# A change to a kernel

A Trainium2 kernel in raw Bass. Each change is traced through the code before it is run; then its result is given, and at the end why.

## The inputs

From the reference program:

~~~python
D_MODEL = 1024
BATCH = 1
SEQ = 256
DEPTH = 2
N_META = 16
D_RNN = D_MODEL
LRU_HEADS = 16
LRU_HEAD_DIM = D_RNN // LRU_HEADS
CONV_A = 4
LRU_C = 8.0
D_CONV = D_MODEL
CONV_B = 3
N_GROUPS = 4
EXPERTS_PER_GROUP = 8
N_EXPERTS = N_GROUPS * EXPERTS_PER_GROUP
TOP_K = 2
D_EXPERT = D_MODEL // 2
BLK = 128
N_MIXERS = 2
N_A_LAYERS = (DEPTH + 1) // 2
N_B_LAYERS = DEPTH // 2
ALPHA = (2.0 * DEPTH) ** 0.25
BETA = (8.0 * DEPTH) ** -0.25
LN_EPS = 1e-5
SSM_GROUP = 16
N_GROUPS_2 = D_MODEL // SSM_GROUP
SSM_STATE = 64
DT_MIN = 1e-3
DT_MAX = 1e-1
N_HEADS = 8
QK_NOPE = 128
QK_ROPE = 64
V_HEAD = 128
Q_LORA = 384
KV_LORA = 256
ROPE_THETA = 10000.0
Q_BLOCK = 128
SM_SCALE = (QK_NOPE + QK_ROPE) ** -0.5
NEG_INF = -1e30
D_FF = 4 * D_MODEL
N_A_LAYERS_2 = DEPTH // 2
N_B_LAYERS_2 = DEPTH - N_A_LAYERS_2
DN_ALPHA = (2 * DEPTH) ** 0.25
DN_BETA = (8 * DEPTH) ** -0.25
RMS_EPS = 1e-6
_drawn_inputs = setup_inputs
def setup_inputs(seed=0):
    out = dict(first_inputs(seed))
    for name, value in second_inputs(seed + 1).items():
        if name != "x":
            out[name + "_2"] = value
    return out
def setup_inputs(seed=0):
    import zlib
    import numpy as np
    out = dict(_drawn_inputs(seed))
    spreads = {}
    factors = {'lru_conv_b': 3.752,
     'lru_b_a': 8.0,
     'lru_b_i': 8.0,
     'moe_b_group': 8.0,
     'moe_b_expert': 7.02,
     'ssm_lam_re_2': 64.0,
     'ssm_lam_im_2': 45.768,
     'ssm_log_dt_2': 46.848,
     'ssm_b_re_2': 63.936,
     'ssm_b_im_2': 64.0,
     'ssm_c_re_2': 64.0,
     'ssm_c_im_2': 64.0,
     'kv_norm_g_2': 8.0,
     'q_norm_g_2': 8.0}
    for name, (base, spread) in spreads.items():
        noise = np.random.default_rng([zlib.crc32(name.encode()), seed]).standard_normal(out[name].shape)
        drawn = base * np.exp(spread * noise) if base else spread * noise
        out[name] = __import__('jax').numpy.asarray(drawn.astype(out[name].dtype))
    for name, factor in factors.items():
        out[name] = (out[name] * factor).astype(out[name].dtype)
    return out
~~~

## The kernel

This version passes the check below. Parts that the changes do not touch are left out, as marked.

~~~python
from contextlib import ExitStack
import math
import numpy as np
import concourse.bass as bass
from concourse import mybir
F32 = mybir.dt.float32
I32 = mybir.dt.int32
U32 = mybir.dt.uint32
ALU = mybir.AluOpType
ACT = mybir.ActivationFunctionType
AX = mybir.AxisListType
P = 128
D = 1024
DC = D // P
NMETA = 16
SEQ = 256
T = NMETA + SEQ
BLOCKS = [(0, NMETA), (NMETA, P), (NMETA + P, P)]
# ... lines 19 to 22 left out
NE = NG * EPG
DE = D // 2
CAP = 32
# ... lines 26 to 39 left out
NCH = SEQ // CHUNK
# ... lines 41 to 47 left out
HEADS, NOPE, ROPE, VH = 8, 128, 64, 128
QL, KVL = 384, 256
SM_SCALE = (NOPE + ROPE) ** -0.5
DFF = 4 * D
NPAIR = DFF // P // 2
BIG = 1.0e30
# ... lines 54 to 59 left out
def first_and_second_block(nc, a, out):
    tab_dram = nc.dram_tensor("s5_tables", [3, P, SLOT], F32).ap()
    ctx = ExitStack()
    with ctx:
        def sb(name, shape, dt=F32):
# ... lines 65 to 70 left out
        def share(kind, counts):
            total = 0
            for name, n in counts:
                shared[name], base[name] = kind, total
                total += n
        for kind in ("var", "sd", "normed"):
            share(kind, [(f"{n}_{kind}", len(b)) for n, b in ln_blocks.items()])
        for kind in ("turned", "hT"):
            share(kind, [(f"x_{kind}", 6)] + [(f"{n}_{kind}", 2 * len(b)) for n, b in ln_blocks.items()])
        share("mixed", [(f"{n}_mixed", len(b)) for n, b in ln_blocks.items() if n.startswith("mix")])
        share("piece", [(f"{n}_piece", 7 if n.startswith("mlp") else 1) for n in ln_blocks if not n.startswith("ffn")])
        share("products", [(f"{n}_products", 7) for n in ("s5", "mlp0", "mla", "mlp1")])
        share("sums", [(f"{n}_sums", k) for n, k in (("s5", 2), ("mlp0", 8), ("mla", 2), ("mlp1", 8))])
        for kind in ("gate_up", "silu", "hidT_ready", "down", "y_ready", "weights_in_slots", "combined"):
            share(kind, [(f"{kind}{l}", NE * (1 + (kind == "gate_up"))) for l in range(2)])
        share("one_hots", [(f"one_hots{l}", NGRP + 1) for l in range(2)])
        share("rows_picked", [(f"rows_picked{l}", NE) for l in range(2)])
        share("xT_ready", [(f"xT_ready{l}", NE + 1) for l in range(2)])
        for kind in ("logits", "choice", "ranks", "totals", "glog", "gexp", "vdiff", "vexp", "choices_ready",
                     "choices_turned", "choices_flat", "choices_spread", "spread_out", "rounds_known"):
            share(kind, [(f"{kind}{l}", 2 if kind in ("choice", "ranks") else 1) for l in range(2)])
        share("masked", [(f"masked{l}", 3 - l) for l in range(2)])
# ... lines 93 to 99 stand in the diff
        share("act_constants", [("lam_exp", 1), ("b_kept", 1), ("p_dt", 1), ("p_tanh", 1), ("p_sin", 4), ("rot_abs", 1), ("rot_ready", 3), ("s5_u_act", 2), ("glu_sig", 4), ("a_tab", 3),
                                ("latent_rms", 2), ("ckvT", 1), ("cqT_a", 2), ("cqT", 1)])
        share("pe_constants", [("par_turned", 1), ("mix0_left_mixed", 1), ("first_picked0", 1), ("gate_half0", 1), ("prep_turned", 23),
                               ("meta_combined", 1), ("mix1_left_mixed", 1), ("first_picked1", 1), ("gate_half1", 1), ("s5_spread", 2), ("s5_back", 2), ("ckv_turned", 1),
                               ("cq_turned", 1), ("qr_turned", 2), ("kr_turned", 1)])
        share("evacuated", [("lru_evac", 16), ("sc_copied", 12), ("s5_g", 2), ("glu_copied", GLU_UNITS)])
        share("left_ready", [("lru_z", 8), ("sc_z", 8), ("s5_y", 8), ("glu_done", 8), ("oT", 8)])
        share("meta_by_dve", [("meta_sum", 1), ("meta_square", 1), ("meta_normed", 1)])
        share("left_normed", [(f"{n}_left", 1) for n in ("mix0", "ffn0", "mix1", "ffn1", "mlp1")])
        share("taken", [("ffn0_taken", 2), ("ffn1_taken", 2)])
        share("gated", [("lru_conv", 8), ("sc_joined", 12), ("s5_rotated", DC), ("glu_joined", GLU_UNITS)])
        share("projected", [("lru_proj", 16), ("sc_unit", 12), ("glu_proj", 8)])
        share("projected_2", [("lru_gated", 8), ("s5_bu", DC), ("scores", 2 * HEADS)])
        share("projected_3", [("s5_summed", DC), ("weighed", HEADS)])
        sems = {}
        def S(name):
            name = shared.get(name, name)
            if name not in sems:
                sems[name] = nc.alloc_semaphore(name)
            return sems[name]
        def nth(name, count):
            return S(name), base.get(name, 0) + count
# ... lines 122 to 130 left out
        before = sb("before", [P, P])
# ... lines 132 to 151 left out
        ps = ctx.enter_context(nc.psum_tensor("ps", [P, 8, 512], F32))
# ... lines 153 to 183 left out
        for i, (n, c0) in enumerate((("lru_x0", D), ("lru_x1", D + 512), ("lru_y0", 0), ("lru_y1", 512))):
# ... lines 185 to 193 left out
        for hf in range(2):
            for i, (n, c0) in enumerate((("cg", D), ("v", 2 * D), ("bg", 0))):
# ... lines 196 to 219 left out
        place, turn, at = {}, {}, 0
# ... lines 221 to 224 left out
        def place_experts(l):
            six = [(at + j) % NSLOT for j in range(6)]
            sets = []
            for b in range(2):
# ... lines 229 to 231 left out
                sets.append({k: s[j] for j, k in enumerate(expert_order[l, b])})
# ... lines 233 to 243 left out
        for name, _, over in plan:
            if name.startswith("experts"):
                place_experts(int(name[-1]))
                at += NSLOT // 2
            else:
                s = at % NSLOT
# ... lines 250 to 252 left out
                at += 1
# ... lines 254 to 259 left out
        def region(start, *shape):
            n = 1
            for x in shape:
                n *= x
            v = work[:, start:start + n]
            if len(shape) == 2:
                return v.rearrange("p (a b) -> p a b", a=shape[0])
            if len(shape) == 3:
                return v.rearrange("p (a b c) -> p a b c", a=shape[0], b=shape[1])
            return v
        pair_bank = ((2, 6), (3, 7), (4, 0), (5, 1))
        def pair_part(j, first, n=1):
            bank, at = next((pair_bank[j % 4][i], row.index(first)) for i, row in enumerate(((2, 6, 1, 3), (4, 5, 7))) if first in row)
            return ps[:, bank, P * at:P * at + P * n]
# ... lines 274 to 276 left out
        def first_sums(p_):
            at = (2048, 5120)[p_] if p_ < 2 else 8192 + 4096 * (p_ % 2)
            return [region(at + 1024 * i, 4, 2, P) for i in range(3)]
# ... lines 280 to 296 left out
        def places_of(n, j):
# ... lines 298 to 307 left out
            return [work[:, at:at + 1024] for at in w], work[:, t:t + 1024]
# ... lines 309 to 331 left out
        TC = SEQ + CONV_B - 1
        HC = TC // 2
# ... lines 334 to 336 left out
        sc_a = region(0, 2, SEQ)
        sc_z = region(1300, DC, SEQ)
        sc_tok = [hT[:, :, NMETA - CONV_B + 1 + HC * b:NMETA - CONV_B + 1 + HC * b + HC] for b in range(2)]
        sc_s1, sc_s2, sc_s4 = (multi[:, 4 * HC * i:4 * HC * i + 4 * HC].rearrange("p (k n) -> p k n", k=4) for i in range(3))
        sc_s3 = sc_tok[1][:, 0:4]
# ... lines 342 to 347 left out
        def sc_sums(u):
            if u == 0:
                places = [work[:, 1812 + 512 * i:2324 + 512 * i] for i in range(3)]
            elif u % 2:
# ... lines 352 to 355 left out
        def sc_part(u, first, n=1):
# ... lines 357 to 359 left out
            at = HC * ((2, 6, 1) if first in (2, 6, 1) else (4, 5, 7)).index(first)
            return ps[:, bank, at:at + n * HC]
        def sc_factors(u, i):
            t1, t2, t4 = sc_sums(u)
            b11, t3, b21, b22 = sc_blocks(u)
            return {1: (b11, sc_tok[0][:, 0:4]), 2: (b21, sc_tok[0][:, 4:8]), 3: (b22, sc_s4), 4: (t4, sc_tok[1][:, 4:8]),
                    5: (t1, sc_s1), 6: (t2, sc_s2), 7: (t3, sc_s3)}[i]
# ... lines 367 to 411 left out
        s5_g = region(4096, DC, SEQ)
        s5_y = region(12288, DC, SEQ)
# ... lines 414 to 416 left out
        glu_val = [region(10752 + 512 * b, 2, SEQ) for b in range(2)]
        glu_gate = [region(11776, 2, SEQ), tmp_a[:, 512:1024].rearrange("p (e n) -> p e n", e=2)]
# ... lines 419 to 425 left out
        def glu_sums(u):
            at = (0, 1536, 6144, 7680)[u % 4]
            return [region(at + 512 * i, 4, P) for i in range(3)]
        def glu_factors(u, i):
            t1, t2, t4 = glu_sums(u)
            b11, t3, b21, b22 = glu_blocks(u)
            return {1: (b11, glu_tok[0][:, 0:4]), 2: (b21, glu_tok[0][:, 4:8]), 3: (b22, glu_s4), 4: (t4, glu_tok[1][:, 4:8]),
                    5: (t1, glu_s1), 6: (t2, glu_s2), 7: (t3, glu_s3)}[i]
        ff = region(0, DFF // P, SEQ)
        qnT = region(0, HEADS, SEQ)
        knT = region(2048, HEADS, SEQ)
        val = region(4096, 2, HEADS * VH)
        qrT = region(6144, HEADS // 2, SEQ)
        krT = region(7168, SEQ)
# ... lines 440 to 448 stand in the diff
        ckvT = region(10880, KVL // P, SEQ)
        cqT = region(11392, QL // P, SEQ)
        cos_t = region(12160, 2, ROPE // 2)
        sin_t = region(12224, 2, ROPE // 2)
        ang = region(12288, 2, ROPE // 2)
        angk = region(12352, 2, ROPE // 2)
        qr_in = region(12416, HEADS, ROPE)
        qr_rot = region(12928, HEADS, ROPE)
        prob = [region(13568 + 256 * b, SEQ) for b in range(2)] + [region(12416 + 256 * b, SEQ) for b in range(2)]
        probT = [region(14080 + 256 * b, 2, P) for b in range(2)]
        sq_sum = region(14592, 64)
# ... lines 460 to 479 left out
        def _(sp):
# ... lines 481 to 483 left out
            def load_experts(l, name):
                w = {"gate": a["moe_w_gate"][l], "up": a["moe_w_up"][l], "down": a["moe_w_down"][l]}
                def load(e, kind):
# ... lines 487 to 493 left out
                    elif kind == "down":
# ... lines 495 to 527 left out
                for e in range(2, NE):
                    if e != EXTRA:
                        for kind in ("gate", "up", "down"):
                            if (e, kind) == (EARLY, "down"):
                                load(AHEAD, kind)
                            elif (e, kind) != (AHEAD, "down"):
# ... lines 534 to 561 left out
            for i, w in enumerate((a["lru_w_a"][0], a["lru_w_i"][0])):
# ... lines 563 to 581 left out
            for h, signal in enumerate((nth("mlp1_left", 1), nth("mlp1_normed", 2))):
                sp.wait_ge(*signal)
                c = slice(512 * h, 512 * h + 512)
                sp.dma_start(out[0, P:SEQ, c], hres[:, 2, c]).then_inc(S("stored"), 16)
            sp.wait_ge(*nth("stored", 48))
        @block.gpsimd
        def _(pool):
            step = [0]
            def link(ins):
                step[0] += 1
                ins.then_inc(S("pool_step"), 1)
                pool.wait_ge(*nth("pool_step", step[0]))
            link(nc.gpsimd.memset(ones[:, :], 1.0))
            nc.gpsimd.affine_select(out=before[:, :], in_=ones[:, :], compare_op=ALU.is_gt, fill=0.0,
# ... lines 596 to 625 left out
            def load_s5():
                for i, src in enumerate((a["ssm_lam_re_2"][0], a["ssm_lam_im_2"][0])):
                    pool.dma_start(pre[0:SG, i, :], src).then_inc(S("s5_loaded"), 16)
                pool.dma_start(pre[0:SG, 2, 0:1], a["ssm_log_dt_2"][0].rearrange("(g o) -> g o", o=1)).then_inc(S("s5_loaded"), 16)
                for i, src in enumerate((a["ssm_b_re_2"][0], a["ssm_b_im_2"][0])):
                    pool.dma_start(raw_b[:, i], src).then_inc(S("s5_loaded"), 16)
                for i, src in enumerate((a["ssm_c_re_2"][0], a["ssm_c_im_2"][0])):
                    pool.dma_start(s5_c[:, i], src.rearrange("(m q) c p -> (q c) m p", q=8)).then_inc(S("s5_loaded"), 16)
            broadcast_rows("mix0")
            pool.wait_ge(*nth("down0", EXTRA + 1))
            broadcast_rows("ffn0")
            load_s5()
            def sc_differences(u):
                b11, b12, b21, b22 = sc_blocks(u)
                t1, t2, t4 = sc_sums(u)
# ... lines 641 to 648 stand in the diff
                    link(nc.gpsimd.tensor_tensor(t1, b12, b11, ALU.subtract))
                    link(nc.gpsimd.tensor_tensor(t2, b22, t1, ALU.subtract))
                    nc.gpsimd.tensor_tensor(t4, b21, t2, ALU.subtract)
                else:
                    nc.gpsimd.tensor_tensor(t1, b12, b11, ALU.subtract).then_inc(S("sc_diff"), 1)
                nc.gpsimd.tensor_tensor(b12, b22, b12, ALU.subtract).then_inc(S("sc_diff"), 1)
            sc_differences(0)
            sc_differences(1)
            pool.wait_ge(*nth("maps_ready", 1))
            for t, (at_, n) in enumerate(((13124, 2048), (4884, SLOT), (8980, SLOT))):
# ... lines 659 to 698 left out
        def _(pe):
            def transposes(n, blocks, hold, only=None, bank=0, left=None, between=None):
                for i, b in enumerate(blocks):
# ... lines 702 to 706 left out
                    elif hold:
# ... lines 708 to 728 left out
            def project_part(name, c, bank, at, t0, n):
                w = slot_view(name, DC, 512)
                for k in range(DC):
                    mm = pe.matmul(ps[:, bank, at:at + n], w[:, k, P * c:P * c + P], hT[:, k, t0:t0 + n],
# ... lines 733 to 780 left out
            def rows_by_products(n, ready, first=4, order=((1, 0), (2, 0), (1, 1), (2, 1), (6, 0), (5, 0), (6, 1), (5, 1))):
                for i, j in order + ((3, 0), (3, 1), (7, 0), (7, 1), (4, 0), (4, 1)):
# ... lines 783 to 792 left out
                    elif i == 7:
# ... lines 794 to 806 left out
            def pair(g):
# ... lines 808 to 817 left out
            def dispatch(blocks, bank):
                for k in range(DC):
                    at = CAP * k
                    for i, b in enumerate(blocks):
                        m = BLOCKS[b][1]
                        mm = pe.matmul(ps[:, bank, at:at + CAP], hres[0:m, b, k:D:DC],
                                       one_hot[0:m, i, 0:CAP], start=(i == 0), stop=(i == len(blocks) - 1), skip_group_check=True)
                return mm
            def pick_rows(l, blocks, e):
                for i, b in enumerate(blocks):
# ... lines 828 to 833 left out
            def combine_rows(l, w, y, first):
                for b in (1, 2):
                    t0 = BLOCKS[b][0] - (0 if l == 0 else NMETA)
                    for q in range(4):
                        r = slice(32 * q, 32 * q + 32)
                        mm = pe.matmul(ps[:, q, SEQ * (b - 1):SEQ * b], w[r, t0:t0 + P], y[r, :],
# ... lines 840 to 846 left out
            def s5_turns(n):
# ... lines 848 to 854 left out
                elif n <= 4:
# ... lines 856 to 861 left out
                elif n <= 6:
# ... lines 863 to 866 left out
                elif n <= 8:
# ... lines 868 to 872 left out
                elif n == 9:
                    pe.wait_ge(*nth("s5_same", 1))
                    mm = pe.matmul(ps[:, 6, 0:ST], spread_ch, skip_in, start=True, stop=True)
                elif n <= 11:
# ... lines 877 to 881 left out
                elif n <= 14:
# ... lines 883 to 890 left out
            def keep_busy(n):
                for _ in range(n):
                    pe.matmul(ps[:, 5, 0:288], before[:, :], w_route[:, 1, :, :].rearrange("p k n -> p (k n)"), start=True, stop=True)
            def moe(l):
# ... lines 895 to 922 left out
                def running_ranks(out_, o, w):
                    for d_ in range(nb):
                        mm = pe.matmul(out_[:, w * d_:w * nb], (before if d_ == 0 else ones)[:, :], o[:, 0:w * (nb - d_)],
                                       start=(d_ == 0), stop=(d_ == nb - 1), skip_group_check=True)
# ... lines 927 to 931 left out
                for h in range(2):
                    for i, b in enumerate(blocks):
# ... lines 934 to 947 left out
                def turn_choices():
                    pe.wait_ge(*nth(f"choices_ready{l}", 1))
                    pe.wait_ge(*nth(f"rounds_known{l}", 1))
                    for i, b in enumerate(blocks):
                        m = BLOCKS[b][1]
                        at = BLOCKS[b][0] - (0 if l == 0 else NMETA)
                        mm = pe.transpose(ps[0:4, 7, at:at + m], choices[0:m, i, :], ident[0:m, 0:m])
                    mm.then_inc(S(f"choices_turned{l}"), 1)
                def spread_choices():
                    nt = T if l == 0 else SEQ
# ... lines 958 to 961 left out
                def keep_rows(b):
                    for q in range(4):
                        pe.matmul(ps[:, q, SEQ * (b - 1):SEQ * b], alphas, hres[:, b, 2 * P * q:2 * P * q + 2 * P],
                                  start=False, stop=False, skip_group_check=True)
                def weigh_in(e):
# ... lines 967 to 972 left out
                    elif l == 0:
# ... lines 974 to 977 left out
                for e in range(NE):
# ... lines 979 to 987 left out
                    else:
                        pe.wait_ge(loaded[gate_], (expert_turn[l, e, "gate"] + 1) * 16)
                        gu = pair(gate_)
# ... lines 991 to 999 left out
                    elif e not in (EARLY, NE - 1):
# ... lines 1001 to 1032 left out
                    elif e == EXTRA:
# ... lines 1034 to 1061 left out
                with pe.If(rounds > 1):
                    pe.wait_ge(*nth(f"y_ready{l}", NE))
                    with pe.Fori(1, rounds) as r:
                        with pe.Fori(0, NE) as e:
# ... lines 1066 to 1070 left out
                            gate_up(xT[0], 4, pair(0)).then_inc(S(f"more_gate_up{l}"), 1)
# ... lines 1072 to 1084 left out
            def lru_gates(m):
# ... lines 1086 to 1088 left out
                for i in range(2):
                    for j in range(2):
                        h = slice(64 * j, 64 * j + 64)
# ... lines 1092 to 1150 left out
            def sc_product(u, i):
                w, x = sc_factors(u, i)
                for k in range(4):
                    mm = pe.matmul(sc_part(u, i), w[:, k, :], x[:, k, :], start=(k == 0), stop=(k == 3), skip_group_check=True)
                return mm
            def sc_rest(u, products):
                for i in products:
                    if i == 3 and u >= 1:
                        pe.wait_ge(*nth("sc_copied", u))
                    mm = sc_product(u, i)
                mm.then_inc(S("sc_unit"), 1)
# ... lines 1162 to 1169 left out
            pe.wait_ge(*nth("ffn0_hT", 2))
            pe.wait_ge(*nth("meta_normed", 1))
            for u in range(3):
                slot_wait(pe, f"sc_{('cg', 'v', 'bg')[u]}0")
                if u == 1:
                    pe.wait_ge(*nth("ffn0_taken", 2))
                for i in (1, 2):
                    sc_product(u, i)
            transposes("ffn0", [1, 2], "ffn0_normed", bank=6, only=1)
            pe.wait_ge(*nth("ffn0_hT", 4))
# ... lines 1180 to 1188 stand in the diff
                if u % 6 < 3:
                    slot_wait(pe, f"sc_{('cg', 'v', 'bg')[u % 3]}{u // 6}")
                pe.wait_ge(*nth("sc_joined", u - 2))
                for i in (1, 2):
                    sc_product(u, i)
                sc_weights_wait(u)
                sc_rest(u, (6, 5, 7, 4, 3))
            pe.wait_ge(*nth("sc_joined", SC_UNITS - 2))
            rows_out("mix1", [1, 2], ["sc_out0", "sc_out1"], sc_z, NMETA, "sc_z")
            moe(1)
# ... lines 1199 to 1201 left out
            halves = (slice(0, 64), slice(64, 128))
            def s5_inputs(i):
                pe.wait_ge(*nth("ffn1_hT", 2 * i + 2))
                for k in range(CHUNK):
                    for q in range(4):
                        r = slice(32 * q, 32 * q + 32)
                        mm = pe.matmul(ps[:, 4 * i + q, 0:SEQ].rearrange("p (m c) -> p m c", m=DC), pick_ch[r, k, :],
# ... lines 1209 to 1229 left out
            def s5_far(g):
# ... lines 1231 to 1233 left out
                for t in range(4):
                    s = 4 * g + t
                    for term, (i, q) in enumerate(((0, q1[:, 0]), (1, q1[:, 1]), (0, q2[:, 1]), (1, q2[:, 0]))):
# ... lines 1237 to 1240 left out
            def s5_back(h):
# ... lines 1242 to 1246 left out
                for k in range(CHUNK):
                    for q in range(4):
                        mm = pe.matmul(ps[32 * q:32 * q + 32, bank + k // 2, SEQ * (k % 2):SEQ * (k % 2) + SEQ].rearrange("p (m c) -> p m c", m=4),
# ... lines 1250 to 1288 left out
            pe.wait_ge(*nth("glu_tokens", 1))
# ... lines 1290 to 1306 left out
            def ff_first(layer, before_):
# ... lines 1308 to 1318 left out
                pe.wait_ge(*nth(f"ff_tokens{layer}", 1))
# ... lines 1320 to 1378 left out
            wkv = slot_view("kv_b", 2, HEADS * (NOPE + VH)).rearrange("p k (h n) -> p k h n", h=HEADS)
            for h in range(HEADS):
                for k in range(2):
                    mm = pe.matmul(ps[:, 2 + h // 2, SEQ * (h % 2):SEQ * (h % 2) + SEQ], wkv[:, k, h, 0:NOPE], ckvT[:, k, :],
# ... lines 1383 to 1424 left out
            for h in range(HEADS):
                name = f"q_b{h // 4}"
                if h == HEADS - 2:
                    rope_turned()
                w = slot_view(name, 3, 768).rearrange("p k (h n) -> p k h n", h=4)
                if h % 2 == 0:
                    pe.wait_ge(*nth("keys_out", h // 2 + 1))
                for k in range(3):
                    mm = pe.matmul(ps[:, 2 + h // 2, SEQ * (h % 2):SEQ * (h % 2) + SEQ], w[:, k, h % 4, 0:NOPE], cqT[:, k, :],
                                   start=(k == 0), stop=(k == 2), skip_group_check=True)
                if h % 2:
                    mm.then_inc(S("queries"), 1)
# ... lines 1437 to 1444 stand in the diff
                              skip_group_check=True)
                for i in range(2):
                    r = slice(64 * i, 64 * i + 64)
                    pe.matmul(score_part(u + i, n), qrT[r, h // 2, P * b:P * b + P], krT[r, 0:n], start=False, stop=True,
                              skip_group_check=True).then_inc(S("scores"), 1)
            def turn(u):
                b = head_and_block(u)[1]
                pe.wait_ge(*nth("prob_normed", u + 1))
                if u >= 2:
                    pe.wait_ge(*nth("probT", u - 1))
                for c in range(b + 1):
                    mm = pe.transpose(ps[:, 4 + u % 2, P * c:P * c + P], prob[u % 4][:, P * c:P * c + P], ident[:, :])
                mm.then_inc(S("prob_turned"), 1)
            def weigh(u):
                h, b = head_and_block(u)
                pe.wait_ge(*nth("probT", u + 1))
                if h >= 2 and b == 0:
                    pe.wait_ge(*nth("oT", h - 1))
                for c in range(b + 1):
                    mm = pe.matmul(ps[:, 6 + h % 2, P * b:P * b + P], val[:, c, VH * h:VH * h + VH], probT[u % 2][:, c, :],
# ... lines 1465 to 1475 stand in the diff
            mlp(1, "mla")
        @block.scalar
        def _(act):
            A = nc.scalar.activation
            step = [0]
            def link(ins):
                step[0] += 1
                ins.then_inc(S("act_step"), 1)
                act.wait_ge(*nth("act_step", step[0]))
            def meta_sd():
                act.wait_ge(*nth("meta_squared", 1))
                A(meta_acc[:, 2, :], ps[:, 5, 0:NTAIL], ACT.Sqrt, scale=1.0 / D, bias=eps_t[:, 0:1]).then_inc(S("meta_sd"), 1)
            def evac_turned(n, blocks, bank=0, only=None, between=None):
                for i, b in enumerate(blocks):
# ... lines 1490 to 1503 left out
            def deviations(n, only=None):
                for i, b in enumerate(ln_blocks[n]):
# ... lines 1506 to 1509 left out
                    A(mean_var[0:m, i, 2:3], mean_var[0:m, i, 1:2], ACT.Sqrt, bias=eps_t[0:m, 0:1]).then_inc(S(f"{n}_sd"), 1)
            def s5_constants(e):
                if e == 8:
                    act.wait_ge(*nth("s5_loaded", 16 * 7))
                    A(raw_b[:, 2], raw_b[:, 0], ACT.Copy).then_inc(S("b_kept"), 1)
                    A(pre[0:SG, 2, 1:2], pre[0:SG, 2, 0:1], ACT.Exp).then_inc(S("p_dt"), 1)
# ... lines 1516 to 1518 left out
                    A(pre[0:SG, 8, :], pre[0:SG, 7, :], ACT.Sin, scale=0.5).then_inc(S("p_sin"), 1)
# ... lines 1520 to 1522 left out
                    A(pre[0:SG, 10, :], pre[0:SG, 10, :], ACT.Sin, scale=-1.0, bias=eps_t[0:SG, 1:2]).then_inc(S("p_sin"), 1)
                for n in TURNS_AT.get(e, ()):
# ... lines 1525 to 1528 left out
                    if 7 <= n <= 8:
                        act.wait_ge(*nth("prep_turned", n + 1))
                        A(c_states[n - 7], ps[:, 6, :].rearrange("p (s c) -> p s c", c=SC), ACT.Copy, scale=(1.0, -1.0)[n - 7])\
# ... lines 1532 to 1542 left out
            def rotations(e):
                if e == 12:
# ... lines 1545 to 1547 left out
                    A(s5_cos, s5_cos, ACT.Sin, scale=-2 * PI_IN, bias=eps_t[:, 1:2]).then_inc(S("rot_ready"), 1)
                if e == 13:
                    A(s5_sines[:, 0], s5_sines[:, 1], ACT.Sin, scale=2 * PI_IN).then_inc(S("rot_ready"), 1)
                    act.wait_ge(*nth("rot_ready", 2))
                    A(s5_sines[:, 1], s5_sines[:, 1], ACT.Sin, scale=-2 * PI_IN).then_inc(S("rot_ready"), 1)
            def s5_inputs_out(i):
                u_of = s5_u.rearrange("p (m q) c -> p q m c", q=4)
                act.wait_ge(*nth("s5_spread", i + 1))
                A(u_of[:, 0:2, :, 32 * i:32 * i + 32], ps[:, 4 * i:4 * i + 2, 0:SEQ].rearrange("p q (m c) -> p q m c", m=DC), ACT.Copy)\
                    .then_inc(S("s5_u_act"), 1)
            def moe(l):
                blocks = moe_blocks[l]
                nb = len(blocks)
                nt = T if l == 0 else SEQ
# ... lines 1562 to 1573 left out
                A(rt[:, 16:16 + 4 * nb], rt[:, 0:4 * nb], ACT.Exp).then_inc(S(f"gexp{l}"), 1)
                act.wait_ge(*nth(f"vdiff{l}", 1))
                A(rt[:, 36:36 + nb], rt[:, 32:32 + nb], ACT.Exp).then_inc(S(f"vexp{l}"), 1)
# ... lines 1577 to 1615 left out
            A(soft[:, 1, :], soft[:, 0, :], ACT.Exp, scale=-1.0).then_inc(S("lam_exp"), 1)
            def lru_gate_act(m):
                act.wait_ge(*nth("lru_gated", m + 1))
                A(lru_r[:, m, :], ps[:, m % 2, 0:T], ACT.Sigmoid, bias=par[:, m, 5:6]).then_inc(S("act_r"), 1)
                A(lru_i[:, m, :], ps[:, 6 + m % 2, 0:T], ACT.Sigmoid, bias=par[:, m, 6:7]).then_inc(S("lru_sig"), 1)
                act.wait_ge(*nth("act_r", m + 1))
                A(lru_r[:, m, :], lru_r[:, m, :], ACT.Tanh, scale=soft[:, 4, m:m + 1]).then_inc(S("lru_tanh"), 1)
# ... lines 1623 to 1649 left out
            for g in range(DC + 1):
                if g < DC:
                    act.wait_ge(*nth("s5_summed", g + 1))
                    A(s5_yr[:, 4 * g:4 * g + 4, :], ps[:, 2 + g % 3, 0:SEQ].rearrange("p (t c) -> p t c", t=4), ACT.Copy).then_inc(S("s5_y"), 1)
# ... lines 1654 to 1684 left out
            A(cos_t, angk, ACT.Sin, scale=-1.0, bias=eps_t[:, 1:2]).then_inc(S("a_tab"), 1)
            for b in range(2):
                for i, (bank, n, full, dst) in enumerate(((2, KVL, KVL + ROPE, ckv), (4, QL, QL, cq))):
                    act.wait_ge(*nth("latent", 2 * b + i + 1))
                    A(dst[:, b, :], ps[:, bank + b, 0:full], ACT.Copy).then_inc(S("latent_out"), 1)
                    A(val[:, 0, 0:n], ps[:, bank + b, 0:n], ACT.Square, accum_out=sq_sum[:, 2 * i + b:2 * i + b + 1])\
                        .then_inc(S("latent_sq"), 1)
                    act.wait_ge(*nth("latent_sq", 2 * b + i + 1))
                    if b == 1:
                        A(sq_sum[:, 4 + 2 * i:6 + 2 * i], sq_sum[:, 2 * i:2 * i + 2], ACT.Sqrt, scale=1.0 / n, bias=eps_t[:, 2:3])\
# ... lines 1695 to 1705 left out
            def qr_evac():
# ... lines 1707 to 1711 left out
                A(krT, ps[:, 7, 0:SEQ], ACT.Copy).then_inc(S("queries_out"), 1)
# ... lines 1713 to 1719 left out
            for u in range(2 * HEADS + 5):
                if 3 <= u < 2 * HEADS + 3:
                    v = u - 3
                    n = head_and_block(v)[1] + 1
                    act.wait_ge(*nth("prob_turned", v + 1))
                    A(probT[v % 2][:, 0:n, :], ps[:, 4 + v % 2, 0:P * n].rearrange("p (c n) -> p c n", n=P), ACT.Copy).then_inc(S("probT"), 1)
                if u >= 7 and u % 4 in (3, 0):
                    h = 2 * ((u - 7) // 4) + (u % 4 == 0)
                    act.wait_ge(*nth("weighed", h + 1))
                    A(oT[:, h, :], ps[:, 6 + h % 2, 0:SEQ], ACT.Copy).then_inc(S("oT"), 1)
# ... lines 1730 to 1736 stand in the diff
        @block.vector
        def _(dve):
            V = nc.vector
            step = [0]
            def link(ins):
                step[0] += 1
                ins.then_inc(S("dve_step"), 1)
                dve.wait_ge(*nth("dve_step", step[0]))
            def statistics(n, i, b):
                m = BLOCKS[b][1]
# ... lines 1747 to 1750 left out
            def normalised(n, i, b):
# ... lines 1752 to 1760 left out
                if n in ("mix0", "mix1", "mlp1") and b == 2:
                    for h in range(2):
                        c = slice(512 * h, 512 * h + 512)
# ... lines 1764 to 1768 left out
            def piece_sums(n, j, ready):
                b11, b12, b21, b22 = (quarter_of(n, j, h, n0) for h in range(2) for n0 in range(2))
                a11, a12, a21, a22 = (tokens_of(n, j, h, b) for b in range(2) for h in range(2))
# ... lines 1772 to 1780 left out
                V.tensor_tensor(s3, a11, a21, ALU.subtract)
                link(V.tensor_tensor(s1, a21, a22, ALU.add))
# ... lines 1783 to 1785 left out
                link(V.tensor_tensor(s2, s1, a11, ALU.subtract))
# ... lines 1787 to 1797 left out
            def piece_tokens(n, j, ready):
                a11, a12, a21, a22 = (tokens_of(n, j, h, b) for b in range(2) for h in range(2))
                s1, s2, s3, s4 = token_sums(n, j)
                dve.wait_ge(*nth(*ready))
                V.tensor_tensor(s3, a11, a21, ALU.subtract)
                link(V.tensor_tensor(s1, a21, a22, ALU.add))
                link(V.tensor_tensor(s2, s1, a11, ALU.subtract))
# ... lines 1805 to 1814 left out
            def mix_norm(n):
                blocks = ln_blocks[n]
                for i, b in enumerate(blocks):
# ... lines 1818 to 1827 left out
                for h, signal in enumerate((nth(f"{n}_left_mixed", 1), nth(f"{n}_mixed", i + 1))):
                    c = slice(512 * h, 512 * h + 512)
# ... lines 1830 to 1845 left out
            def next_one_hots(l, g):
# ... lines 1847 to 1849 left out
                one_hots(l, slice(0, P))
            def slot_weights(l, e):
                nt = T if l == 0 else SEQ
                w, u, at = weights_t[e % 2][:, 0:nt], weights_u[:, 0:nt], slot_ids[:, e:e + 1]
# ... lines 1854 to 1857 left out
                V.scalar_tensor_tensor(out=w, in0=spread[:, 0, 0:nt], scalar=at, in1=spread[:, 2, 0:nt], op0=ALU.is_equal, op1=ALU.mult)
                link(V.scalar_tensor_tensor(out=u, in0=spread[:, 1, 0:nt], scalar=at, in1=spread[:, 3, 0:nt],
# ... lines 1860 to 1874 left out
            def route(l):
                nb = len(moe_blocks[l])
                rt = tmp_a[:, :]
                def v3(t, at, w):
                    return t[:, at:at + nb * w].rearrange("p (b w) -> p b w", b=nb)
                def both_of(t, at, w):
                    return t[:, at:at + 2 * nb * w].rearrange("p (k b w) -> p k b w", k=2, b=nb)
# ... lines 1882 to 1885 left out
                first, far, leads = (rt[:, at:at + nb] for at in (64, 68, 84))
                cmax, nround, fl = rt[:, 96:97], rt[:, 97:98], rt[:, 100:108]
                ix, rk, p2 = (rt[:, at:at + 2 * nb] for at in (112, 120, 128))
# ... lines 1889 to 1909 left out
                link(V.tensor_reduce(gm, lo[:, :, 0:NG], AX.X, ALU.max))
# ... lines 1911 to 1915 left out
                rest = slice(nb - 2, nb)
# ... lines 1917 to 1927 left out
                link(V.tensor_reduce(gidx, pen, AX.X, ALU.max))
                link(V.tensor_tensor(pen, down_from(NG), wide(gidx, NG), ALU.not_equal))
                for j in range(nb):
                    V.scalar_tensor_tensor(out=em[:, j].rearrange("p (g e) -> p g e", g=NG),
                                           in0=pen[:, j].unsqueeze(2).to_broadcast([P, NG, EPG]), scalar=-BIG,
# ... lines 1933 to 1950 left out
                link(V.tensor_reduce(x1, at_least[:, 0], AX.X, ALU.max))
# ... lines 1952 to 1957 left out
                link(V.tensor_reduce(x2, at_least[:, 1], AX.X, ALU.max))
# ... lines 1959 to 1962 left out
                link(V.tensor_reduce(gsum, gexp, AX.X, ALU.add))
# ... lines 1964 to 1974 left out
                link(V.tensor_reduce(rk, picked.rearrange("p k b e -> p (k b) e"), AX.X, ALU.add))
                link(V.tensor_tensor(cmp8, wide(rk, MAX_ROUNDS - 1, 2 * nb),
                                     marks[:, :].unsqueeze(1).to_broadcast([P, 2 * nb, MAX_ROUNDS - 1]), ALU.is_ge))
                link(V.tensor_reduce(p2, cmp8, AX.X, ALU.add))
# ... lines 1979 to 1981 left out
                one_hots(l, slice(CAP, P))
                V.tensor_copy(choices[:, 0:nb, 0:2], slots_left[:, 0:nb, :]).then_inc(S(f"choices_ready{l}"), 1)
                dve.wait_ge(*nth(f"totals{l}", 1))
                link(V.tensor_reduce(cmax, ps[:, 7, P:P + 32], AX.X, ALU.max))
                link(V.tensor_scalar(fl, marks[:, :], cmax, None, ALU.is_lt))
                link(V.tensor_reduce(nround, fl, AX.X, ALU.add))
# ... lines 1988 to 2032 left out
            def prep_powers():
                dve.wait_ge(*nth("prep_turned", 1))
                for h in range(2):
                    r = slice(64 * h, 64 * h + 64)
# ... lines 2037 to 2079 left out
            def prep_output(k):
# ... lines 2081 to 2085 left out
                for i, (x, y, op) in enumerate(((re, im, ALU.add), (im, re, ALU.subtract))):
# ... lines 2087 to 2095 left out
            def s5_constants(e):
# ... lines 2097 to 2100 left out
                for n in TURNS_AT.get(e, ()):
                    if n == 0:
                        prep_powers()
                    elif n in (5, 6):
# ... lines 2105 to 2107 left out
                    elif n == 9:
# ... lines 2109 to 2111 left out
                    elif n in (10, 11):
                        dve.wait_ge(*nth("prep_turned", n + 1))
                        for h in range(2):
                            r = slice(64 * h, 64 * h + 64)
# ... lines 2116 to 2175 left out
            def moe(l):
# ... lines 2177 to 2202 left out
                with dve.If(rounds > 1):
                    nb, nt = len(blocks), T if l == 0 else SEQ
                    w, u, at = weights_t[0][:, 0:nt], weights_u[:, 0:nt], slot_ids[:, NE:NE + 1]
                    dve.wait_ge(*nth(f"combined{l}", NE))
                    V.tensor_scalar(slots_left[:, 0:nb, :], slots_left[:, 0:nb, :], float(-P), None, ALU.add)
                    V.tensor_scalar(at, slot_ids[:, 0:1], float(ROUND_ROWS), None, ALU.add).then_inc(S(f"more_at{l}"), 1)
                    with dve.Fori(1, rounds) as r:
                        with dve.Fori(0, NE) as e:
# ... lines 2211 to 2220 left out
                            V.scalar_tensor_tensor(out=w, in0=spread[:, 0, 0:nt], scalar=at, in1=spread[:, 2, 0:nt],
                                                   op0=ALU.is_equal, op1=ALU.mult)
                            V.scalar_tensor_tensor(out=u, in0=spread[:, 1, 0:nt], scalar=at, in1=spread[:, 3, 0:nt],
# ... lines 2224 to 2237 left out
                            V.tensor_scalar(at, at, float(CAP), None, ALU.add).then_inc(S(f"more_at{l}"), 1)
                            dve.wait_ge(*nth(f"more_combined{l}", n + 1))
                dve.end_ifs()
                def meta_rows():
                    x_ = meta_x.rearrange("p (q h) t -> p h q t", h=2)
                    tail = slice(NMETA - NTAIL, NMETA)
# ... lines 2244 to 2249 left out
                    V.tensor_reduce(meta_acc[:, 0, :], meta_x.rearrange("p c t -> p t c"), AX.X, ALU.add).then_inc(S("meta_sum"), 1)
                over_d = lambda t: t.unsqueeze(1).to_broadcast([P, DC, NTAIL])
                def meta_deviations():
# ... lines 2253 to 2256 left out
                    V.tensor_reduce(meta_acc[:, 1, :], meta_x.rearrange("p c t -> p t c"), AX.X, ALU.add).then_inc(S("meta_square"), 1)
# ... lines 2258 to 2265 left out
                for i, b in enumerate((1, 2)):
                    x, sums = tmps[i % 2], ps[:, 0:4, SEQ * i:SEQ * i + SEQ]
# ... lines 2268 to 2273 left out
                    elif i == 0:
# ... lines 2275 to 2282 left out
                    if i == 0:
                        for h in range(2):
                            c = slice(512 * h, 512 * h + 512)
# ... lines 2286 to 2297 left out
            for q in range(4):
                r = slice(32 * q, 32 * q + 32)
# ... lines 2300 to 2306 left out
            link(V.tensor_reduce(slot_ids[:, NE:NE + 1], quarter[:, 4:8], AX.X, ALU.add))
# ... lines 2308 to 2363 left out
            V.tensor_scalar(quad_sum, iota_e[:, 0:NMETA], slot_ids[:, NE:NE + 1], None, ALU.is_equal).then_inc(S("quad_sum"), 1)
            dve.wait_ge(*nth("lru_sqrt", 1))
            for m in range(DC):
                lru_scan(m)
                if m == 3:
                    for c in range(4):
                        lru_out(c)
            for m in range(4, DC):
                lru_out(m)
            moe(0)
# ... lines 2374 to 2382 stand in the diff
                b21, b22 = sc_blocks(u)[2:]
                dve.wait_ge(*nth("sc_diff", 2 * u))
                link(V.tensor_tensor(t2, b22, t1, ALU.subtract))
                V.tensor_tensor(t4, b21, t2, ALU.subtract).then_inc(S("sc_weights"), 1)
            def sc_joined(u):
                two_ = lambda t: t.rearrange("p (a n) -> p a n", a=2)
                one = lambda t: t.unsqueeze(1).to_broadcast([P, 2, HC])
                both = sc_join[u % 3]
                dve.wait_ge(*nth("sc_copied", u + 1))
                link(V.tensor_tensor(two_(both[:, 0, :]), one(sc_p1[u % 2]), two_(sc_part(u, 2, 2)), ALU.add))
# ... lines 2393 to 2395 left out
            def sc_gates(j):
                dve.wait_ge(*nth("sc_joined", 3 * j + 2))
                link(V.tensor_tensor(sc_cv, sc_cv, sc_cg, ALU.mult))
                for c in range(2):
                    ins = V.tensor_scalar(sc_a[:, c], sc_cv[:, c, 0:SEQ], par[:, 2 * j + c, 8:9], None, ALU.mult)
                for k in range(1, CONV_B):
                    link(ins)
                    for c in range(2):
                        ins = V.scalar_tensor_tensor(out=sc_a[:, c], in0=sc_cv[:, c, k:k + SEQ], scalar=par[:, 2 * j + c, 8 + k:9 + k],
# ... lines 2405 to 2407 left out
            sc_tokens()
# ... lines 2409 to 2421 left out
            for i in range(2):
                dve.wait_ge(*nth("s5_spread", i + 1))
                V.tensor_copy(u_of[:, 2:4, :, 32 * i:32 * i + 32], ps[:, 4 * i + 2:4 * i + 4, 0:SEQ].rearrange("p q (m c) -> p q m c", m=DC))\
# ... lines 2425 to 2455 left out
            def glu_tokens():
                a11, a12, a22 = glu_tok[0][:, 0:4], glu_tok[0][:, 4:8], glu_tok[1][:, 4:8]
                dve.wait_ge(*nth("s5_g", 2))
                link(V.tensor_tensor(glu_s1, glu_s3, a22, ALU.add))
                V.tensor_tensor(glu_s3, a11, glu_s3, ALU.subtract)
                link(V.tensor_tensor(glu_s2, glu_s1, a11, ALU.subtract))
                V.tensor_tensor(glu_s4, a12, glu_s2, ALU.subtract).then_inc(S("glu_tokens"), 1)
# ... lines 2463 to 2485 left out
            glu_tokens()
            glu_weights(3)
            for u in range(GLU_UNITS):
# ... lines 2489 to 2491 left out
                elif u == 4:
                    piece_sums("s5", 0, ("glu_done", 4))
                elif u == 6:
# ... lines 2495 to 2544 left out
            def first_tokens(layer, before_):
                a11, a12, a22 = hT_b[0][:, 0:4], hT_b[0][:, 4:8], hT_b[1][:, 4:8]
                dve.wait_ge(*nth(f"{before_}_hT", 4))
                link(V.tensor_tensor(ff_s1, ff_s3, a22, ALU.add))
                V.tensor_tensor(ff_s3, a11, ff_s3, ALU.subtract)
                link(V.tensor_tensor(ff_s2, ff_s1, a11, ALU.subtract))
                V.tensor_tensor(ff_s4, a12, ff_s2, ALU.subtract).then_inc(S(f"ff_tokens{layer}"), 1)
# ... lines 2552 to 2564 left out
            def mlp(layer, before_):
                first_tokens(layer, before_)
                first_weights(layer, 2)
                for j in range(NPAIR):
# ... lines 2569 to 2571 left out
                    elif j % 2 and 5 <= j < 12:
                        first_weights(layer, (j + 3) // 2)
                    elif j in (13, 15):
# ... lines 2575 to 2603 left out
            def latent_norm(i):
# ... lines 2605 to 2607 left out
                link(V.reciprocal(sq_sum[:, 8 + 2 * i:10 + 2 * i], sq_sum[:, 4 + 2 * i:6 + 2 * i]))
                for b in range(2):
                    V.scalar_tensor_tensor(out=x[:, b, 0:n], in0=x[:, b, 0:n], scalar=sq_sum[:, 8 + 2 * i + b:9 + 2 * i + b],
# ... lines 2611 to 2621 left out
            for b in range(2):
                dve.wait_ge(*nth("q_rope", b + 1))
                src = ps[:, (7, 0)[b], :].rearrange("p (h n) -> p h n", h=HEADS)
                rotate(src, qr_rot_b[b], HEADS, b).then_inc(S("q_rotated"), 1)
                dve.wait_ge(*nth("q_rotated", b + 1))
            for j in range(2):
                weights_ahead(j)
            dve.wait_ge(*nth("attn_left", 1))
            def mask_and_max(u):
                b = head_and_block(u)[1]
                n = P * (b + 1)
# ... lines 2633 to 2653 stand in the diff
                if u < 2 * HEADS:
                    mask_and_max(u)
            dve.wait_ge(*nth("weighed", HEADS))
            piece_sums("mla", 0, ("oT", 4))
            piece_sums("mla", 1, ("oT", HEADS))
            first_weights(1, 0)
            product_norm("mla")
            first_weights(1, 1)
            mlp(1, "mla")
def kernel(**inputs):
# ... lines 2664 to 2676 left out
    out = nc.dram_tensor("out_0", (1, SEQ, D), F32, kind="ExternalOutput").ap()
# ... lines 2678 to 2680 left out
~~~

## The check

Each version is built for the chip and then run in the instruction-level simulator with its race detector on. The run must end, and the outputs must be finite and agree with the reference within bounds. A version can fail by a data race, a semaphore race, a deadlock, NaN or inf, wrong values, a read of memory that it has not written, or a refusal by the build. The simulator fills memory that was never written with NaN and refuses most reads of bytes that still belong to an earlier tile.

## Change 1, to the kernel above

~~~diff
--- before.py
+++ after.py
@@ -93,7 +93,7 @@
         for kind in ("ff_pair", "ff_copied", "ff_sq"):
             share(kind, [(f"{kind}{l}", NPAIR) for l in range(2)])
         share("ff_weights", [("sc_weights", SC_UNITS - 1), ("glu_weights", GLU_UNITS)] + [(f"ff_weights{l}", 8) for l in range(2)])
-        share("ff_tokens", [("sc_tokens", 1), ("glu_tokens", 1)] + [(f"ff_tokens{l}", 1) for l in range(2)])
+        share("ff_tokens", [("sc_tokens", 4), ("glu_tokens", 1)] + [(f"ff_tokens{l}", 1) for l in range(2)])
         share("dve_constants", [("par_ready", 1), ("lam", 1), ("soft", 1), ("p_half", 1), ("p_theta", 1), ("s5_coef", 1),
                                 ("s5_x", 4), ("s5_same", 1), ("s5_shift", 1), ("s5_d", 1), ("maps_ready", 1),
                                 ("rot_turns", 1), ("sel_ready", 1), ("s5_u_dve", 2), ("angles", 1)])
@@ -440,9 +440,7 @@
         def head_and_block(u):
             return 2 * (u // 4) + u % 2, u // 2 % 2
         def score_part(u, n):
-            pair = u // 2
-            at = SEQ * (pair // 2 % 2)
-            return ps[:, (2 + 2 * (pair % 2) + u % 2) % 4, at:at + n]
+            return ps[:, (2 + u % 4) % 4, 0:n]
         oT = region(8192, HEADS, SEQ)
         ckv = region(9472, 2, KVL + ROPE)
         cq = region(10112, 2, QL)
@@ -641,8 +639,10 @@
                 slot_wait(pool, f"sc_{('cg', 'v', 'bg')[u % 3]}{u // 6}")
                 if u == 0:
                     pool.wait_ge(*nth("meta_normed", 1))
-                elif u <= 2:
+                elif u == 1:
                     pool.wait_ge(*nth("ffn0_normed", u))
+                elif u == 2:
+                    pool.wait_ge(*nth("sc_tokens", 4))
                 else:
                     pool.wait_ge(*nth("sc_unit", u - 1))
                 if u == 0:
@@ -1180,9 +1180,13 @@
             for u in range(2):
                 sc_weights_wait(u)
                 sc_product(u, 4)
-            pe.wait_ge(*nth("sc_tokens", 1))
+            for step, i in enumerate((5, 7)):
+                pe.wait_ge(*nth("sc_tokens", step + 1))
+                for u in range(2):
+                    sc_product(u, i)
+            pe.wait_ge(*nth("sc_tokens", 4))
             for u in range(2):
-                sc_rest(u, (6, 5, 7, 3))
+                sc_rest(u, (6, 3))
             sc_weights_wait(2)
             sc_rest(2, (6, 5, 7, 4, 3))
             for u in range(3, SC_UNITS):
@@ -1437,8 +1441,8 @@
             pe.wait_ge(*nth("attn_left", 1))
             def two_scores(u):
                 h, b = head_and_block(u)
-                if u >= 8:
-                    pe.wait_ge(*nth("score_max", u - 6))
+                if u >= 4:
+                    pe.wait_ge(*nth("score_max", u - 2))
                 n = P * (b + 1)
                 for i in range(2):
                     pe.matmul(score_part(u + i, n), qnT[:, h + i, P * b:P * b + P], knT[:, h + i, 0:n], start=True, stop=False,
@@ -1465,11 +1469,12 @@
                                    start=(c == 0), stop=(c == b), skip_group_check=True)
                 if b == 1:
                     mm.then_inc(S("weighed"), 1)
+            two_scores(0)
             for u in range(2 * HEADS + 4):
-                if u < 2 * HEADS and u % 2 == 0:
-                    two_scores(u)
                 if 3 <= u < 2 * HEADS + 3:
                     turn(u - 3)
+                if u < 2 * HEADS - 2 and u % 2 == 0:
+                    two_scores(u + 2)
                 if u >= 4:
                     weigh(u - 4)
             rows_by_products("mla", "oT")
@@ -1730,7 +1735,7 @@
                 if u < 2 * HEADS:
                     n = P * (head_and_block(u)[1] + 1)
                     act.wait_ge(*nth("score_max", u + 1))
-                    A(prob[u % 4][:, 0:n], prob[u % 4][:, 0:n], ACT.Exp, bias=sq_sum[:, 16 + u:17 + u], scale=1.0,
+                    A(prob[u % 4][:, 0:n], prob[u % 4][:, 0:n], ACT.Exp, bias=sq_sum[:, 16 + u:17 + u], scale=-1.0,
                       accum_out=sq_sum[:, 32 + u:33 + u]).then_inc(S("prob_exp"), 1)
             mlp(1, "mla")
             deviations("mlp1")
@@ -2374,9 +2379,11 @@
             def sc_tokens():
                 a11, a12, a22 = sc_tok[0][:, 0:4], sc_tok[0][:, 4:8], sc_tok[1][:, 4:8]
                 dve.wait_ge(*nth("ffn0_hT", 4))
-                link(V.tensor_tensor(sc_s1, sc_s3, a22, ALU.add))
-                V.tensor_tensor(sc_s3, a11, sc_s3, ALU.subtract)
-                link(V.tensor_tensor(sc_s2, sc_s1, a11, ALU.subtract))
+                V.tensor_tensor(sc_s1, sc_s3, a22, ALU.add).then_inc(S("sc_tokens"), 1)
+                dve.wait_ge(*nth("sc_tokens", 1))
+                V.tensor_tensor(sc_s3, a11, sc_s3, ALU.subtract).then_inc(S("sc_tokens"), 1)
+                V.tensor_tensor(sc_s2, sc_s1, a11, ALU.subtract).then_inc(S("sc_tokens"), 1)
+                dve.wait_ge(*nth("sc_tokens", 3))
                 V.tensor_tensor(sc_s4, a12, sc_s2, ALU.subtract).then_inc(S("sc_tokens"), 1)
             def sc_weights(u):
                 t1, t2, t4 = sc_sums(u)
@@ -2633,21 +2640,18 @@
                 dve.wait_ge(*nth("scores", u + 1))
                 if u >= 4:
                     dve.wait_ge(*nth("prob_turned", u - 3))
-                x = prob[u % 4]
-                sc = score_part(u, n)
-                d_ = slice(P * b, P * b + P)
-                if b == 1:
-                    V.tensor_scalar(x[:, 0:P], sc[:, 0:P], SM_SCALE, None, ALU.mult)
-                link(V.scalar_tensor_tensor(out=x[:, d_], in0=sc[:, d_], scalar=SM_SCALE, in1=causal, op0=ALU.mult, op1=ALU.add))
-                V.tensor_reduce(sq_sum[:, 16 + u:17 + u], x[:, 0:n], AX.X, ALU.max, negate=True).then_inc(S("score_max"), 1)
+                V.tensor_tensor_reduce(out=prob[u % 4][:, 0:n], in0=score_part(u, n), in1=mask[:, SEQ - n:SEQ], scale=-SM_SCALE,
+                                       scalar=3.0e38, op0=ALU.add, op1=ALU.min, accum_out=sq_sum[:, 16 + u:17 + u])\
+                    .then_inc(S("score_max"), 1)
             def normalise(u):
                 b = head_and_block(u)[1]
                 n = P * (b + 1)
                 dve.wait_ge(*nth("prob_exp", u + 1))
                 link(V.reciprocal(sq_sum[:, 32 + u:33 + u], sq_sum[:, 32 + u:33 + u]))
                 V.tensor_scalar(prob[u % 4][:, 0:n], prob[u % 4][:, 0:n], sq_sum[:, 32 + u:33 + u], None, ALU.mult).then_inc(S("prob_normed"), 1)
-            causal = region(12416 + 512, P)
-            link(V.tensor_scalar(causal, before[:, :], -BIG, None, ALU.mult))
+            mask = region(12416 + 512, SEQ)
+            V.memset(mask[:, 0:P], 0.0)
+            link(V.tensor_scalar(mask[:, P:SEQ], before[:, :], -BIG, None, ALU.mult))
             for u in range(2 * HEADS + 2):
                 if 2 <= u:
                     normalise(u - 2)
~~~

### Trace

1. Hunks in order.
- `share("ff_tokens")`: `sc_tokens` count 1 → 4; bases of `glu_tokens`, `ff_tokens0/1` move by 3.
- `score_part`: bank `(2 + u % 4) % 4`, always columns `0:n`.
- `sc_differences`: `u == 2` waits `sc_tokens` 4 instead of `ffn0_normed` 2.
- PE conv block: products 5 and 7 for units 0, 1 go early, on `sc_tokens` 1 and 2; 6 and 3 on 4.
- `two_scores`: waits `score_max` `u - 2` from `u >= 4`.
- PE attention loop: `two_scores(0)` before it, `two_scores(u + 2)` after `turn`.
- ACT `Exp`: `scale=-1.0`.
- DVE `sc_tokens`: four increments in place of links.
- `mask_and_max`: one `tensor_tensor_reduce`; `mask` of `SEQ` columns at `work` 12928, a memset plus a `tensor_scalar`.

2. Semaphore `ff_tokens`. Bases become 0, 4, 5, 6, read through `nth`. DVE gives 1, 2, 3, 4, then 5 (`glu_tokens`), 6, 7, all from one FIFO queue. Can increments 2 and 3 be confused, since no wait lies between them? Both are attached to DVE instructions in program order, and PE's wait for 2 needs only the `sc_s3` write, the earlier one. The counts match.

3. DVE hazards in `sc_tokens`. Instruction 1 reads `sc_s3` and writes `sc_s1`; the wait for 1 precedes the overwrite of `sc_s3` and the read of `sc_s1`. Instruction 4 reads `sc_s2` after the wait for 3. `sc_s3` is `sc_tok[1][:, 0:4]`; PE product 7 reads it after count 2, product 5 reads `sc_s1` after count 1, product 3 reads `sc_s4` after count 4. Each reader follows its writer's increment.

4. Weights of the early products. Product 5 reads `t1`, product 7 reads `t3` (`b12` overwritten by pool). Both come after `sc_weights_wait(u)` for u = 0, 1 on PE. Its body is left out. For u = 1, `sc_weights` waits `sc_diff` 2·1 = 2; pool gives u = 0 one increment, then u = 1 two (`t1` → 2, `b12` → 3). So `sc_weights` 1 alone covers `t1`, and `b12` needs count 3 from `sc_weights_wait`. Between that call and the old product 7 the only wait was `sc_tokens` 1, and the new product 7 still follows that call and waits `sc_tokens` 2, so moving product 7 forward drops no covering wait.

5. PSUM order of the conv products. New order per unit: 4, 5, 7, 6, 3, with units 0 and 1 interleaved. Does a `start=True` of one group clear an open group's bits? The Trainium skill, PSUM — Partial Sum Buffer, says `first_mm` clears the bits of the whole bank × quadrant but not the data. Each `sc_product` issues k = 0..3 back to back, `start=(k == 0)`, so no group is open when another starts. `sc_rest(1, (6, 3))` still waits `sc_copied` 1 before product 3. The bank lines of `sc_part` are left out; products 5 and 7 of unit 1 precede that wait as they did before.

6. Pool wait for u = 2. Is `ffn0_normed` 2 still implied? `sc_tokens` 4 needs `ffn0_hT` 4, which follows PE's `transposes("ffn0", [1, 2], "ffn0_normed", bank=6, only=1)`, held on `ffn0_normed`. The new wait is later along that chain. A cycle? Besides its own counts, DVE's `sc_tokens()` waits only `ffn0_hT` 4, and PE reaches those transposes without `sc_diff`. The call site for u = 2 is left out.

7. Score banks. Units 0..3 use banks 2, 3, 0, 1; unit u reuses the bank of u − 4. `two_scores(4)` writes banks 2, 3 and waits `score_max` 2, the reads of units 0, 1. `two_scores(8)` waits 6, covering units 4, 5 in banks 2, 3. `two_scores(14)` writes banks 0, 1 and waits 12, units 10, 11. `score_max` now rides on the instruction that reads PSUM. `two_scores(2)` has no such wait; it follows `attn_left` 1, and its banks 0, 1 are the same as before. Within a pair, `start=True` goes to two different banks, then the rope terms accumulate.

8. Attention loop for deadlock. PE issues scores 0, scores 2 (u = 0), scores 4 (u = 2, needs `score_max` 2: DVE masks 0, 1 without `prob_turned`), turn 0, turn 1, scores 6 (needs 4: masks 2, 3, with normalise 0, 1 depending on ACT exp only). At u = 6, turn 3 precedes scores 8, which needs mask 5; that waits `prob_turned` 2, issued at u = 4. At u = 12, scores 14 needs mask 11, `prob_turned` 8 from turn 7 at u = 10. ACT before exp 7 waits `weighed` 1 (weigh 2, PE u = 6, after scores 8, which needs no exp beyond 3). Every wait points backwards; all 16 units are issued.

9. Mask bytes. `mask` is 12928..13184, inside `qr_rot` (12928..13440), just past `prob[3]` (12672..12928). The old `causal` covered 12928..13056, and both new writes follow `dve.wait_ge(*nth("attn_left", 1))`, under which `qr_rot` is given up. Does the memset reach its reader ordered? It has no increment, but the linked `tensor_scalar` behind it waits on completion in the same FIFO queue, and the first reader of columns 0:128 is unit 2. The Trainium skill, VectorE: DVE Perf Modes, says a semaphore or an intervening DVE op removes the stale same-engine read. Both halves are written before use.

10. Values. b = 0: n = 128, `mask[:, 128:256]` is the diagonal mask. b = 1: zeros, then the diagonal. With scale applied to `in0 + in1`, x = −s·(score + mask), masked entries about +7.2e28, finite. The min from 3.0e38 is −max of scaled scores. ACT computes exp(−x + bias) = exp(s·score − max); masked entries give 0. The diagonal entry keeps each row's sum positive.

11. Legality of the fused instruction. One PSUM tensor input, one SBUF input, fp32 output and accumulator, all from partition 0. Whether the builder accepts `tensor_tensor_reduce` with add/min, and applies `scale` before the reduction, the Trainium skill does not say.

12. Weighing. No race, cycle or unwritten read follows from the printed lines. The riskiest new access is `two_scores` rewriting a bank DVE reads, closed by `pe.wait_ge(*nth("score_max", u - 2))`. The remaining doubt is the builder's handling of the fused instruction. A pass is expected.

Verdict before the run: it passes the check (chance of passing: 66 in 100).

### Result

The version passed the check. It also gave the right result on a Trainium2 chip.

## Why change 1 passed

A near version failed with a data race:

~~~text
PsumBankConflict: PSUM bank conflict (core 0): DVE READ(ps) and the earlier PE WRITE(ps) both use PSUM bank 2, partitions 0-31, and nothing orders them: the earlier instruction is PE instruction #6932 and engine DVE is only synchronized with PE instructions through #6926.
Prior Instruction I-9148 :  PE Matmult out=[dt.float32@ps_set+1280:[[4096, 128], [1, 128]]] in=[dt.float32@work_set+2560:[[16384, 128], [1, 128]], dt.float32@work_set+512:[[16384, 128], [1, 128]]] start_tensor_calc=True stop_tensor_calc=False tile_size=(128, 128) tile_position=(0, 0) 
[cut]
~~~

From that version to this one:

~~~diff
--- before.py
+++ after.py
@@ -441,7 +441,5 @@
             return 2 * (u // 4) + u % 2, u // 2 % 2
         def score_part(u, n):
-            pair = u // 2
-            at = SEQ * (pair // 2 % 2)
-            return ps[:, (2 + 2 * (pair % 2) + u % 2) % 4, at:at + n]
+            return ps[:, (2 + u % 4) % 4, 0:n]
         oT = region(8192, HEADS, SEQ)
         ckv = region(9472, 2, KVL + ROPE)
@@ -1444,6 +1442,6 @@
             def two_scores(u):
                 h, b = head_and_block(u)
-                if u >= 8:
-                    pe.wait_ge(*nth("score_max", u - 6))
+                if u >= 4:
+                    pe.wait_ge(*nth("score_max", u - 2))
                 n = P * (b + 1)
                 for i in range(2):
@@ -1474,8 +1472,8 @@
             two_scores(0)
             for u in range(2 * HEADS + 4):
+                if 3 <= u < 2 * HEADS + 3:
+                    turn(u - 3)
                 if u < 2 * HEADS - 2 and u % 2 == 0:
                     two_scores(u + 2)
-                if 3 <= u < 2 * HEADS + 3:
-                    turn(u - 3)
                 if u >= 4:
                     weigh(u - 4)
~~~

The weakest place is the score banks: PE writes them while DVE reads earlier units. The rule comes from the message and from the Trainium skill, PSUM — Partial Sum Buffer: two engines on one bank × quadrant need an order between them even on disjoint columns.

The near version kept `at = SEQ * (pair // 2 % 2)`, so units 0 and 4 shared bank 2 at columns 0 and 256. `two_scores(4)` had no wait under `if u >= 8`. The message's PE output at +1280 is 2·512 + 256, width 128, `start_tensor_calc=True`; its operands at 512 and 2560 are `qnT` and `knT` of head 2. That is unit 4. The DVE read is unit 0's, which waits only on `scores` 1: in the near version the matmul that raises that count stands six matmuls before unit 4's first, which matches the message's #6926 and #6932.

Here `score_part` gives `(2 + u % 4) % 4`, and `if u >= 4: pe.wait_ge(*nth("score_max", u - 2))` holds `two_scores(4)` until units 0 and 1 have left banks 2 and 3.

The original kernel had the same column split. It issued `two_scores(4)` at u = 4, after `turn(0)` had waited on `prob_normed` 1, which DVE raises behind masks 0 and 1. Issuing `two_scores(u + 2)` two trips earlier removed that cover.

The trace in hindsight. Step 7 decided it: banks 2, 3, 0, 1 and waits 2, 6, 12 recount correctly.

The result settles step 11's doubt: the build accepted `tensor_tensor_reduce` with add/min, and the values were right in the simulator and on the chip, which also bears out step 10's assumed place of `scale`. Steps 4, 5 and 6 rested on left-out lines (`sc_weights_wait`, the banks of `sc_part`, the call of `sc_differences(2)`). Step 9 took it that `attn_left` 1 frees `qr_rot`, although its increment is not printed. The race detector raised nothing at any of these.

To carry over. When score matmuls are issued earlier than DVE's reads of previous units, list the PSUM bank of each unit, not its columns, and find the wait that puts each new PE write after the last DVE read of that bank.
